# A change to a kernel

A Trainium2 kernel in Tile. Each change is traced through the code before it is run; then its result is given, and at the end why.

## The inputs

From the reference program:

~~~python
D_MODEL = 1024
BATCH = 1
SEQ = 256
DEPTH = 2
GRID_W = 64
CTX_LEN = 256
EPS = 1e-6
N_MOD = 6
A_HEADS = 4
A_HEAD_DIM = 128
A_CHUNK = 128
A_WIDTH = A_HEADS * A_HEAD_DIM
B_HEADS = 4
B_DK = 64
B_DV = 128
B_QK = B_HEADS * B_DK
B_V = B_HEADS * B_DV
B_GATE_RANK = 16
B_GATE_TEMP = 16.0
B_CHUNK = 64
B_COLS = 2 * B_QK + 2 * B_V + 2 * B_GATE_RANK
EVEN_IN = 2 * A_WIDTH + B_COLS
EVEN_OUT = A_WIDTH + B_V
C_HEADS = 16
C_NOPE = 64
C_ROPE = 32
C_VDIM = 64
C_Q_RANK = 256
C_KV_RANK = 256
ODD_SPLITS = (C_Q_RANK, C_KV_RANK, C_ROPE)
ODD_IN = C_Q_RANK + C_KV_RANK + C_ROPE
C_OUT = C_HEADS * C_VDIM
C_SCALE = (C_NOPE + C_ROPE) ** -0.5
Q_BLOCK = 128
ROPE_BASE = 10000.0
FF_HIDDEN = 2816
N_EXPERTS = 8
TOP_K = 2
MOE_HIDDEN = 3584
N_EVEN = (DEPTH + 1) // 2
N_ODD = DEPTH // 2
kernel_name = 'hybrid_dit_gmlp_gla_mla_moe'
~~~

The reference program's inputs, by name, type and shape:

~~~text
x: float32 [1, 256, 1024]
c: float32 [1, 1024]
ctx: float32 [1, 256, 1024]
c_ctx: float32 [1024]
mod_w: float32 [2, 1024, 6144]
mod_b: float32 [2, 6144]
norm_mix_g: float32 [2, 1024]
norm_ffn_g: float32 [2, 1024]
final_g: float32 [1024]
ev_w_in: float32 [1, 1024, 2592]
a_ln_g: float32 [1, 512]
a_ln_b: float32 [1, 512]
a_ws: float32 [1, 4, 128, 128]
a_bs: float32 [1, 4, 128]
b_gate_w: float32 [1, 2, 16, 256]
b_gate_b: float32 [1, 2, 256]
b_norm_g: float32 [1, 128]
ev_w_out: float32 [1, 1024, 1024]
od_w_in: float32 [1, 1024, 544]
c_q_norm_g: float32 [1, 256]
c_w_uq: float32 [1, 256, 1536]
c_kv_norm_g: float32 [1, 256]
c_w_ukv: float32 [1, 256, 2048]
od_w_out: float32 [1, 1024, 1024]
ff_w_gate: float32 [1, 1024, 2816]
ff_w_up: float32 [1, 1024, 2816]
ff_w_down: float32 [1, 2816, 1024]
moe_router: float32 [1, 1024, 8]
moe_w_gate: float32 [1, 8, 1024, 3584]
moe_w_up: float32 [1, 8, 1024, 3584]
moe_w_down: float32 [1, 8, 3584, 1024]
~~~

## The kernel

This version passes the check below. Parts that the changes do not touch are left out, as marked.

~~~python
import numpy as np
from contextlib import ExitStack
import concourse.bass as bass
import concourse.tile as tile
from concourse import mybir
from concourse.masks import make_identity
from concourse._compat import with_exitstack
F = mybir.dt.float32
R = mybir.dt.float32r
I32 = mybir.dt.int32
AF = mybir.ActivationFunctionType
OP = mybir.AluOpType
AX = mybir.AxisListType
P = 128
D = 1024
T = 512
NCTX = 256
KD = D // P
EPS = 1e-6
FF = 2816
E = 8
HID = 3584
HEADS = 16
SCALE = 96.0 ** -0.5
BIG = 1.0e4
C_MODB = 0
C_NMIX = 96
C_NFFN = 112
C_C = 128
C_CCTX = 136
C_FIN = 144
C_GATEB = 152
C_BNORM = 156
C_QN = 157
C_KVN = 159
NCOL = 161
STREAMS = ((0, slice(0, NCTX)), (1, slice(NCTX, T)))
LAT = ((1, slice(0, T - NCTX)),)
@with_exitstack
def hybrid_kernel(ctx: ExitStack, tc: tile.TileContext, A, out, dbg=None, stop=None):
    nc = tc.nc
    v, s, g, pe, sy = nc.vector, nc.scalar, nc.gpsimd, nc.tensor, nc.sync
    cp = ctx.enter_context(tc.tile_pool(name="cp", bufs=1))
    sp = ctx.enter_context(tc.tile_pool(name="sp", bufs=4))
    pools = {"c": cp, "h": ctx.enter_context(tc.tile_pool(name="h", bufs=8))}
    def phase(psum, **tags):
        if "stack" in pools:
            pools["stack"].close()
        st = pools["stack"] = ExitStack()
        for tag, n in psum.items():
            pools[tag] = st.enter_context(tc.tile_pool(name="p_" + tag, bufs=n, space=bass.MemoryType.PSUM))
        for tag, n in tags.items():
            pools[tag] = st.enter_context(tc.tile_pool(name="p_" + tag, bufs=n))
    ctx.callback(lambda: pools["stack"].close())
    def C(shape, name, dt=F):
        return pools["c"].tile(shape, dt, tag=name, name=name)
    def U(name, dt=F, tag="u", n=512):
        return pools[tag].tile([P, n], dt, tag=tag, name=name)
    def HL(name):
        return U(name + "_h", R, "hi", 2048), U(name + "_l", R, "lo", 2048)
    def PS(name, tag="ps"):
        return pools[tag].tile([P, 512], F, tag=tag, name=name)
    def f(t):
        return t.bitcast(F)
    def raw(src, name):
        t = U(name, F, "w", 2048)
        n = 1
        for d in src.shape[1:]:
            n *= d
        tv = t[:, :n]
        if len(src.shape) == 3:
            tv = tv.rearrange("p (k n) -> p k n", k=src.shape[1])
        sy.dma_start(tv, src)
        return t, n
    def piece(src, name):
        t, n = raw(src, name)
        hi, lo = HL(name)
        s.activation(hi[:, :n], t[:, :n], AF.Copy)
        v.tensor_sub(lo[:, :n], t[:, :n], f(hi[:, :n]))
        k = src.shape[1]
        return (hi[:, :n].rearrange("p (k n) -> p k n", k=k),
                lo[:, :n].rearrange("p (k n) -> p k n", k=k))
    def rows(src, k):
        return src.rearrange("(k p) n -> p k n", p=P)
    def split(hi, lo, src):
        s.activation(hi, src, AF.Copy)
        v.tensor_sub(lo, src, f(hi))
    def mm3(o, pairs, start=True, stop=True):
        n = len(pairs)
        for i, (lh, ll, rh, rl) in enumerate(pairs):
            pe.matmul(o, lh, rh, start=start and i == 0, stop=False)
            pe.matmul(o, lh, rl, start=False, stop=False)
            pe.matmul(o, ll, rh, start=False, stop=stop and i == n - 1)
    phase(dict(ps=3, pg=3, px=2), w=3, hi=2, lo=2, n=16, g=14, ya=4, u=6, kz=2, qz=4, sm=2, S=4, e=4)
    cols = C([P, NCOL], "cols")
    sy.dma_start(cols, A["cols"])
    ident = C([P, P], "ident")
    make_identity(nc, ident)
    ones = C([P, P], "ones")
    g.memset(ones, 1.0)
# ... lines 101 to 108 left out
    def load_h():
        hs = []
        for k in range(KD):
            t = U(f"h{k}", tag="h")
            sy.dma_start(t, A["hT"][k * P:(k + 1) * P, :])
            hs.append(t)
        return hs
    mc = [C([P, 48, 2], f"mc{l}") for l in range(2)]
    amix = [C([P, KD, 2], f"am{l}") for l in range(2)]
    affn = [C([P, KD, 2], f"af{l}") for l in range(2)]
    def mod_steps(l, G):
        ps = PS(f"mod{l}{G}", "px")
        for k in range(KD):
            w, _ = raw(A["mod_w"][l, k * P:(k + 1) * P, 2048 * G:2048 * (G + 1)], f"mw{l}{G}{k}")
            for j in range(4):
                pe.matmul(ps[32 * j:32 * j + 32, :], cond[:, k, :], w[:, 512 * j:512 * (j + 1)],
                          start=(k == 0), stop=(k == KD - 1))
            if k < KD - 1:
                yield
        ev = U(f"mev{l}{G}")
        v.tensor_copy(ev, ps)
        pt = PS(f"mt{l}{G}", "px")
        for i in range(4):
            pe.transpose(pt[:, i * P:(i + 1) * P], ev[:, i * P:(i + 1) * P], ident)
        src = pt.rearrange("p (i j x) -> p j i x", i=4, j=4)
        b0 = C_MODB + 48 * l + 16 * G
        for st in range(2):
            v.tensor_add(mc[l][:, 16 * G:16 * (G + 1), st].rearrange("p (j i) -> p j i", j=4),
                         src[:, :, :, st],
                         cols[:, b0:b0 + 16].rearrange("p (j i) -> p j i", j=4))
        if G == 0:
            for st in range(2):
                v.scalar_tensor_tensor(amix[l][:, :, st], mc[l][:, 8:16, st], 1.0,
                                       cols[:, C_NMIX + 8 * l:C_NMIX + 8 * l + 8], op0=OP.add, op1=OP.mult)
        if G == 2:
            for st in range(2):
                v.scalar_tensor_tensor(affn[l][:, :, st], mc[l][:, 32:40, st], 1.0,
                                       cols[:, C_NFFN + 8 * l:C_NFFN + 8 * l + 8], op0=OP.add, op1=OP.mult)
        yield
    background = []
    def step(n=1):
        for _ in range(n):
            while background:
                if next(background[0], "end") != "end":
                    break
                background.pop(0)
    def drain():
        while background:
            step()
    def square_sum(tiles, W, name):
        acc = None
        for k, t in enumerate(tiles):
            q = U(f"{name}sq{k}")
            s.activation(q[:, :W], t, AF.Square)
            if acc is not None:
                v.tensor_add(q[:, :W], q[:, :W], acc[:, :W])
            acc = q
        return acc
    def rstd_cols(accs, W, n, name):
        nt = W // P
        ps = PS(name + "ss", "px")
        for i, acc in enumerate(accs):
            for x in range(nt):
                c = nt * i + x
                pe.matmul(ps[:, c:c + 1], acc[:, x * P:(x + 1) * P], ones[:, 0:1], start=True, stop=True)
        r = sp.tile([P, 16], F, tag="rstd", name=name + "r")
        m = nt * len(accs)
        s.activation(r[:, :m], ps[:, :m], AF.Sqrt, bias=epsc, scale=1.0 / n)
        v.reciprocal(r[:, :m], r[:, :m])
        return r
    def spread(r, c0, W, name):
        ps = PS(name + "b", "px")
        for x in range(W // P):
            dg = sp.tile([P, P], F, tag="diag", name=f"{name}d{x}")
            v.tensor_scalar(dg, ident, r[:, c0 + x:c0 + x + 1], None, op0=OP.mult)
            pe.matmul(ps[:, x * P:(x + 1) * P], ones, dg, start=True, stop=True)
        return ps
    def rstd_of(tiles, W, n, name):
        return spread(rstd_cols([square_sum(tiles, W, name)], W, n, name), 0, W, name)
    def norm_mod(hs, W, streams, a, mcl, sh, name, sq=None):
        sq = sq or square_sum(hs, W, name)
        r = spread(rstd_cols([sq], W, D, name), 0, W, name)
        his, los, ts = [], [], []
        def low(k):
            for st, sl in streams:
                v.scalar_tensor_tensor(los[k][:, sl], ts[k][:, sl], mcl[:, sh + k, st:st + 1], f(his[k][:, sl]),
                                       op0=OP.add, op1=OP.subtract)
        for k in range(KD):
            t = U(f"{name}t{k}")
            hi, lo = U(f"{name}h{k}", R, "n"), U(f"{name}l{k}", R, "n")
            for st, sl in streams:
                v.scalar_tensor_tensor(t[:, sl], hs[k][:, sl], a[:, k, st:st + 1], r[:, sl],
                                       op0=OP.mult, op1=OP.mult)
                s.activation(hi[:, sl], t[:, sl], AF.Identity, bias=mcl[:, sh + k, st:st + 1])
            his.append(hi)
            los.append(lo)
            ts.append(t)
            if k:
                low(k - 1)
        low(KD - 1)
        return his, los
    def residual(k, ps, mcl, gi, streams, hs):
        for st, sl in streams:
            v.scalar_tensor_tensor(hs[k][:, sl], ps[:, sl], mcl[:, gi + k, st:st + 1], hs[k][:, sl],
                                   op0=OP.mult, op1=OP.add)
    w_in = A["ev_w_in"][0]
    def w_in_piece(c0, n, name):
        return piece(rows(w_in[:, c0:c0 + n], KD), name)
    first = mod_steps(0, 0)
    for _ in range(4):
        next(first)
    h = load_h()
    sq = square_sum(h, T, "n0")
    for _ in first:
        pass
    wgf = w_in_piece(2464, 128, "wgf")
    wk = w_in_piece(1280, 256, "wk")
    background += [mod_steps(0, 1), mod_steps(0, 2)]
    nh, nl = norm_mod(h, T, STREAMS, amix[0], mc[0], 0, "n0", sq)
    def proj_T(c0, n, name, pre=None):
        for j in range(0, n, 256):
            m = min(256, n - j)
            wh, wl = pre or w_in_piece(c0 + j, m, f"{name}{j}")
            step(2)
            for cc in range(0, m, P):
                ps = PS(f"{name}ps{j + cc}")
                mm3(ps, [(wh[:, k, cc:cc + P], wl[:, k, cc:cc + P], nh[k], nl[k]) for k in range(KD)])
                yield (j + cc) // P, ps
    def proj_tok(c0, name):
        for j in range(2):
            wh, wl = w_in_piece(c0 + 256 * j, 256, f"{name}{j}")
            step(2)
            for tp in range(2):
                ps = PS(f"{name}ps{j}{tp}")
                for t in range(2):
                    tt = slice((2 * tp + t) * P, (2 * tp + t + 1) * P)
                    o = ps[:, 256 * t:256 * (t + 1)]
                    mm3(o, [(nh[k][:, tt], nl[k][:, tt], wh[:, k], wl[:, k]) for k in range(KD)])
                    yield 2 * tp + t, slice(256 * j, 256 * (j + 1)), o
# ... lines 248 to 250 left out
        mf = U(f"mf{d}")
# ... lines 252 to 266 left out
    qz = {}
# ... lines 268 to 271 left out
    sm = []
# ... lines 273 to 276 left out
    for _, ps in proj_T(2464, 128, "gf", wgf):
        s.activation(gft, ps, AF.Copy)
    DP = [(d, p) for d in range(2) for p in range(2)]
    z4, a4 = U("z4", F, "kz", 2048), U("a4", F, "kz", 2048)
    for i, (d, p) in enumerate(DP):
        ps = PS(f"lg{d}{p}", "pg")
# ... lines 283 to 297 left out
    for p, ps in proj_T(1280, 256, "kx", wk):
        kt[p] = U(f"k{p}", tag="g")
        s.activation(kt[p], ps, AF.Copy)
    for p, ps in proj_T(1024, 256, "qx"):
# ... lines 302 to 304 left out
    for t, cc, ps in proj_tok(1536, "vx"):
        s.activation(vt[t][:, cc], ps, AF.Copy)
    kz = U("kz", tag="kz", n=2048)
    g.memset(kz, 0.0)
    ots = []
    for p in range(2):
        ki, S = {}, {}
        for d in range(2):
# ... lines 313 to 321 left out
            decay = sp.tile([P, 8], F, tag="decay", name=f"dec{d}{p}")
# ... lines 323 to 382 left out
    for hd, ps in proj_T(2048, 512, "rx"):
# ... lines 384 to 392 left out
    for t, nm in ((lng, "a_ln_g"), (lnb, "a_ln_b"), (bsb, "a_bs")):
# ... lines 394 to 400 left out
    for t, cc, ps in proj_tok(512, "zv"):
# ... lines 402 to 412 left out
    for hd, ps in proj_T(0, 512, "ux"):
# ... lines 414 to 425 left out
    yh, yl = [], []
# ... lines 427 to 430 left out
    if dbg:
        dbg("yh", [f(t) for t in yh])
    def out_proj(w, xh, xl, W, mcl, gi, streams, hs, name):
        for j in range(4):
            wh, wl = piece(rows(w[:, 256 * j:256 * (j + 1)], KD), f"{name}{j}")
            for cc in range(2):
                ps = PS(f"{name}p{j}{cc}")
                mm3(ps[:, :W], [(wh[:, k, P * cc:P * (cc + 1)], wl[:, k, P * cc:P * (cc + 1)],
                                 xh[k][:, :W], xl[k][:, :W]) for k in range(KD)])
                residual(2 * j + cc, ps, mcl, gi, streams, hs)
    h = load_h()
    out_proj(A["ev_w_out"][0], yh, yl, T, mc[0], 16, STREAMS, h, "wo")
    if dbg:
        dbg("h_mix0", h)
    if stop == "mix0":
        return
    phase(dict(ps=6, px=2), w=5, hi=3, lo=3, n=16, u=16)
    def ff_piece(i, which):
        return piece(rows(A["ff_w_" + which][0, :, 256 * i:256 * (i + 1)], KD), f"f{which}{i}")
    pre = [ff_piece(0, "gate"), ff_piece(0, "up")]
    nh, nl = norm_mod(h, T, STREAMS, affn[0], mc[0], 24, "m0")
    NF = FF // 256
    def ff_down(i, act):
        wh, wl = piece(A["ff_w_down"][0, 256 * i:256 * (i + 1), :].rearrange("(f p) d -> p f d", p=P), f"fd{i}")
        for k in range(KD):
            ps = PS(f"fdp{i}{k}")
            cc = slice(k * P, (k + 1) * P)
            mm3(ps, [(wh[:, j, cc], wl[:, j, cc], act[j][0], act[j][1]) for j in range(2)])
            residual(k, ps, mc[0], 40, STREAMS, h)
    prev = None
    background += [mod_steps(1, 0), mod_steps(1, 1), mod_steps(1, 2)]
    for i in range(NF):
# ... lines 463 to 467 left out
        for j in range(2):
# ... lines 469 to 474 left out
            v.tensor_mul(a, a, pu)
            ah, al = U(f"fh{i}{j}", R), U(f"fl{i}{j}", R)
            split(ah, al, a)
            act.append((ah, al))
        if prev is not None:
            ff_down(*prev)
# ... lines 481 to 485 left out
        dbg("h_ff0", h)
    if stop == "ff0":
        return
    phase(dict(ps=3, sc=2, pt=2, px=1), w=3, hi=2, lo=2, n=16, u=5, o=8, vv=10, kh=5, ph=7, pr=4, lr=9)
    hl = [t[:, NCTX:] for t in h]
    NQ = T - NCTX
    w_in1 = A["od_w_in"][0]
    def swap(dst, src):
        for a in range(2):
            g.tensor_copy(dst[..., :, a, :], src[..., :, 1 - a, :])
    wckv = piece(rows(w_in1[:, 256:512], KD), "wckv")
    zero = U("zero")
# ... lines 498 to 506 left out
    for x in (krh, krl):
        swap(x[:, :, 96:128].rearrange("p k (g a c) -> p k g a c", g=2, a=2),
             f(x[:, :, 64:96]).rearrange("p k (g a c) -> p k g a c", g=2, a=2))
    rope = U("rope", tag="lr")
    sy.dma_start(rope[64:128, :], A["rope"])
    nh, nl = norm_mod(h, T, STREAMS, amix[1], mc[1], 0, "n1")
    def low_rank(w, gcol, W, off, name):
        wh, wl = w
        raws = []
        for cc in range(2):
            ps = PS(f"{name}p{cc}")
            mm3(ps[:, :W], [(wh[:, k, P * cc:P * (cc + 1)], wl[:, k, P * cc:P * (cc + 1)],
                             nh[k][:, off:], nl[k][:, off:]) for k in range(KD)])
            x = U(f"{name}x{cc}")
            s.activation(x[:, :W], ps[:, :W], AF.Copy)
            raws.append(x)
        r = rstd_of([x[:, :W] for x in raws], W, 256, name + "n")
        res = []
        for cc in range(2):
            x = raws[cc]
            v.scalar_tensor_tensor(x[:, :W], x[:, :W], cols[:, gcol + cc:gcol + cc + 1], r[:, :W],
                                   op0=OP.mult, op1=OP.mult)
            if W * cc % 512 == 0:
                hi, lo = U(f"{name}h{cc}", R, "lr"), U(f"{name}l{cc}", R, "lr")
            ws = slice(W * cc % 512, W * cc % 512 + W)
            split(hi[:, ws], lo[:, ws], x[:, :W])
            res.append((hi[:, ws], lo[:, ws]))
        return res
# ... lines 535 to 537 left out
    ps = PS("krp")
# ... lines 539 to 545 left out
    def two(ap):
        return ap[:, None, NCTX:].to_broadcast([ap.shape[0], 2, NQ])
# ... lines 548 to 561 left out
        for pr in range(4):
# ... lines 563 to 577 left out
    def up_weights(half):
        t, n = raw(rows(A["c_w_ukv"][0, :, 1024 * half:1024 * (half + 1)], 2), f"wkv{half}")
        tv = t.rearrange("p (k h s c) -> p k s h c", k=2, h=8, s=2)
        eh, el = [x.rearrange("p (k s h c) -> p k s h c", k=2, s=2, h=8) for x in HL(f"wkv{half}")]
        for k in range(2):
            s.activation(eh[:, k], tv[:, k], AF.Copy)
            v.tensor_sub(el[:, k], tv[:, k], f(eh[:, k]))
        return eh, el
    def values(half, eh, el):
        vs = []
        for tt in range(4):
            ps = PS(f"vp{half}{tt}")
            sl = slice(tt * P, (tt + 1) * P)
            mm3(ps, [(ckv[k][0][:, sl], ckv[k][1][:, sl], eh[:, k, 1], el[:, k, 1]) for k in range(2)])
            vh, vl = U(f"vh{half}{tt}", R, "vv"), U(f"vl{half}{tt}", R, "vv")
            split(vh, vl, ps)
            vs.append((vh, vl))
        return vs
    def scores(half, pr, Q, eh, el):
        ps = PS(f"kp{half}{pr}")
# ... lines 598 to 600 left out
        for j in range(2):
# ... lines 602 to 605 left out
            for qq in range(2):
# ... lines 607 to 610 left out
                mx = sp.tile([P, 1], F, tag="mx", name="mx" + nm)
# ... lines 612 to 614 left out
                sm_ = sp.tile([P, 1], F, tag="sum", name="sum" + nm)
                s.activation(e, sc, AF.Exp, bias=mx, scale=SCALE, accum_out=sm_)
                dg = sp.tile([P, P], F, tag="diag", name="dg" + nm)
# ... lines 618 to 620 left out
        return res
    def attend(half, pr, probs, vs, oh, ol):
        pts = []
        for j in range(2):
# ... lines 625 to 654 left out
    for half in range(2):
        eh, el = up_weights(half)
        vs = None
        for pr in range(4):
            probs = scores(half, pr, qs[half][pr], eh, el)
            if prev is not None:
                attend(*prev)
            if vs is None:
                vs = values(half, eh, el)
            prev = (half, pr, probs, vs, oh[4 * half + pr], ol[4 * half + pr])
    attend(*prev)
    out_proj(A["od_w_out"][0], oh, ol, NQ, mc[1], 16, LAT, hl, "wo1")
    if dbg:
        dbg("h_mix1", h)
    if stop == "mix1":
        return
    phase(dict(ps=6, px=2), w=6, hi=3, lo=3, u=40)
    pools["c"] = pools["stack"].enter_context(tc.tile_pool(name="cm", bufs=1))
    wg, wu, wd = A["moe_w_gate"], A["moe_w_up"], A["moe_w_down"]
    NB = HID // 512
    XC = 32
    def up_piece(w, e, b, half, name):
        src = w[0, e, 512 * half:512 * (half + 1), 512 * b:512 * (b + 1)]
        if len(src.shape) == 3:
            return src.rearrange("a (k p) n -> p (a k) n", p=P)
        return src.rearrange("(k p) n -> p k n", p=P)
    def down_piece(e, r0):
        src = wd[0, e, r0:r0 + 256, :]
        if len(src.shape) == 3:
            return src.rearrange("a (k p) n -> p (a k) n", p=P)
        return src.rearrange("(k p) n -> p k n", p=P)
    def split_piece(t, n, k, name):
        hi, lo = HL(name)
        s.activation(hi[:, :n], t[:, :n], AF.Copy)
        v.tensor_sub(lo[:, :n], t[:, :n], f(hi[:, :n]))
        return [x[:, :n].rearrange("p (k n) -> p k n", k=k) for x in (t, hi, lo)]
    r = rstd_of(hl, NQ, D, "m1")
    mf = []
    for k in range(KD):
        t = U(f"mf{k}")
        v.scalar_tensor_tensor(t[:, :NQ], hl[k], affn[1][:, k, 1:2], r[:, :NQ], op0=OP.mult, op1=OP.mult)
        s.activation(t[:, :NQ], t[:, :NQ], AF.Identity, bias=mc[1][:, 24 + k, 1:2])
        mf.append(t)
    rw = C([P, KD, E], "rw")
    sy.dma_start(rw, A["moe_router"][0].rearrange("(k p) e -> p k e", p=P))
    def iota_of(shape, name, pattern, base=0, mult=0):
        t = C(shape, name)
        g.iota(t, pattern=pattern, base=base, channel_multiplier=mult, allow_small_or_imprecise_dtypes=True)
        return t
    iota = iota_of([P, 2 * P], "iota", [[1, 2 * P]])
    iotax = iota_of([P, 4, XC], "iotax", [[0, 4], [1, XC]], base=P)
    ie = iota_of([P, E], "ie", [[1, E]])
    pref = iota_of([P, 2, E], "pref", [[0, 2], [-1, E]], base=8)
    tri = C([P, P], "tri")
    g.memset(tri, 1.0)
    g.affine_select(tri, tri, pattern=[[1, P]], compare_op=OP.is_gt, fill=0.0, base=0, channel_multiplier=-1)
    quarter = C([P, 4], "quarter")
    g.memset(quarter, 0.0)
    for q in range(4):
        g.memset(quarter[32 * q:32 * q + 32, q:q + 1], 1.0)
    lg = C([P, 2, E], "lg")
    ps = PS("rlog")
    for tt in range(2):
        for k in range(KD):
            pe.matmul(ps[:, E * tt:E * (tt + 1)], mf[k][:, tt * P:(tt + 1) * P], rw[:, k],
                      start=(k == 0), stop=(k == KD - 1))
    v.tensor_copy(lg.rearrange("p t e -> p (t e)"), ps[:, :2 * E])
    def bc(x, shape):
        return x.to_broadcast(shape)
    oneh, top = [], []
    for r_ in range(2):
        mx = C([P, 2, 1], f"top{r_}")
        v.reduce_max(mx[:, :, 0], lg, axis=AX.X)
        eq = C([P, 2, E], f"oh{r_}")
        v.tensor_tensor(eq, lg, bc(mx, [P, 2, E]), op=OP.is_equal)
        v.tensor_mul(eq, eq, pref)
        one = C([P, 2, 1], f"first{r_}")
        v.reduce_max(one[:, :, 0], eq, axis=AX.X)
        v.tensor_tensor(eq, pref, bc(one, [P, 2, E]), op=OP.is_equal)
        if r_ == 0:
            v.scalar_tensor_tensor(lg, eq, -3.0e38, lg, op0=OP.mult, op1=OP.add)
        oneh.append(eq)
        top.append(mx)
    sel = C([P, 2, E], "sel")
    v.tensor_add(sel, oneh[0], oneh[1])
    ps = PS("rank")
    pe.matmul(ps[:, 0:E], tri, sel[:, 0], start=True, stop=True)
    pe.matmul(ps[:, E:2 * E], tri, sel[:, 1], start=True, stop=False)
    pe.matmul(ps[:, E:2 * E], ones, sel[:, 0], start=False, stop=True)
    pe.matmul(ps[:, 2 * E:3 * E], ones, sel[:, 0], start=True, stop=False)
    pe.matmul(ps[:, 2 * E:3 * E], ones, sel[:, 1], start=False, stop=True)
    rg = C([P, 2, 2, E], "rg")
    rank, gates = rg[:, 0], rg[:, 1]
    v.tensor_scalar(rank, sel, -BIG, BIG, op0=OP.mult, op1=OP.add)
    v.tensor_add(rank, rank, ps[:, :2 * E].rearrange("p (t e) -> p t e", t=2))
    e2 = C([P, 2, 1], "e2")
    v.tensor_sub(e2, top[1], top[0])
    s.activation(e2, e2, AF.Exp)
    w1 = C([P, 2, 1], "w1")
    v.tensor_scalar(w1, e2, 1.0, None, op0=OP.add)
    v.reciprocal(w1, w1)
    v.tensor_mul(e2, e2, w1)
    v.tensor_tensor(gates, oneh[0], bc(w1, [P, 2, E]), op=OP.mult)
    gt2 = C([P, 2, E], "gt2")
    v.tensor_tensor(gt2, oneh[1], bc(e2, [P, 2, E]), op=OP.mult)
    v.tensor_add(gates, gates, gt2)
    NO = E - 1
    cnt, key = C([P, E], "cnt"), C([P, E], "key")
    v.tensor_copy(cnt, ps[:, 2 * E:3 * E])
    v.scalar_tensor_tensor(key, cnt, 8.0, ie, op0=OP.mult, op1=OP.subtract)
    v.memset(key[:, 0:1], -100.0)
    gtr, pos = C([P, E, E], "gtr"), C([P, E], "pos")
    v.tensor_tensor(gtr, bc(key[:, None, :], [P, E, E]), bc(key[:, :, None], [P, E, E]), op=OP.is_gt)
    v.reduce_sum(pos, gtr, axis=AX.X)
    oho = C([P, NO, E], "oho")
    v.tensor_tensor(oho, bc(pos[:, None, :], [P, NO, E]), bc(ie[:, :NO, None], [P, NO, E]), op=OP.is_equal)
    pick = C([P, NO, E], "pick")
    idx, cnts = C([P, NO], "idx"), C([P, NO], "cnts")
    for src, dst in ((ie, idx), (cnt, cnts)):
        v.tensor_tensor(pick, oho, bc(src[:, None, :], [P, NO, E]), op=OP.mult)
        v.reduce_sum(dst, pick, axis=AX.X)
    idxi = C([P, NO], "idxi", I32)
    v.tensor_copy(idxi, idx)
    rgo = C([P, 2, 2, NO], "rgo")
    for x in range(2):
        for tt in range(2):
            v.tensor_tensor(pick, oho, bc(rg[:, x, tt][:, None, :], [P, NO, E]), op=OP.mult)
            v.reduce_sum(rgo[:, x, tt], pick, axis=AX.X)
    lens, over = C([P, 4], "lens"), C([P, 5], "over")
    v.tensor_copy(lens[:, 0:1], cnt[:, 0:1])
    v.tensor_copy(lens[:, 2:4], cnts[:, 1:3])
    v.tensor_scalar(lens[:, 1:2], cnts[:, 0:1], -float(XC), None, op0=OP.add)
    v.tensor_scalar(over[:, 0:4], lens, float(P), None, op0=OP.is_gt)
    v.reduce_max(over[:, 4:5], over[:, 0:4], axis=AX.X)
    overi = C([P, 5], "overi", I32)
    v.tensor_copy(overi, over)
    mth, mtl = [[None] * 2 for _ in range(2)], [[None] * 2 for _ in range(2)]
    for tt in range(2):
        for half in range(2):
            pt = PS(f"mtp{tt}{half}")
            for x in range(4):
                pe.transpose(pt[:, x * P:(x + 1) * P], mf[4 * half + x][:, tt * P:(tt + 1) * P], ident)
            a, b = U(f"mth{tt}{half}", R), U(f"mtl{tt}{half}", R)
            split(a, b, pt)
            mth[half][tt], mtl[half][tt] = a, b
    def select(rk, gt, s0, name, more=False):
        def one(places, nm):
            st = U(nm + "s", R)
            sl = [st[:, tt * P:(tt + 1) * P] for tt in range(2)]
            pt = PS(nm + "st", "px")
            for tt in range(2):
                v.tensor_scalar(sl[tt], places, rk[tt], None, op0=OP.is_equal)
                pe.transpose(pt[:, tt * P:(tt + 1) * P], f(sl[tt]), ident)
            for tt in range(2):
                pe.matmul(pt[:, NQ:NQ + 1], f(sl[tt]), gt[tt], start=(tt == 0), stop=(tt == 1))
            gs = sp.tile([P, 1], F, tag="gs", name=nm + "gs")
            v.tensor_copy(gs, pt[:, NQ:NQ + 1])
            return sl, pt, gs
        sl, pt, gs = one(iota[:, s0:s0 + P], name)
        slT = U(name + "sT", R)
        v.tensor_copy(slT[:, :NQ], pt[:, :NQ])
        res = dict(sl=sl, slT=slT, gs=gs, name=name, more=more)
        if more:
            sx, pt, gsx = one(iotax.rearrange("p a b -> p (a b)"), name + "x")
            sxT = []
            for q in range(4):
                if q % 2 == 0:
                    t = U(f"{name}sxT{q}", R)
                sxT.append(t[:, NQ * (q % 2):NQ * (q % 2 + 1)])
                v.tensor_scalar(sxT[q], pt[:, :NQ], quarter[:, q:q + 1], None, op0=OP.mult)
            res.update(sx=sx, sxT=sxT, gsx=gsx)
        return res
    def gather(ga):
        name, sl = ga["name"], ga["sl"]
        xh, xl = ga["x"] = [], []
        for half in range(2):
            for src, dst, nm in ((mth, xh, "xh"), (mtl, xl, "xl")):
                ps = PS(f"{name}{nm}p{half}", "px")
                for x in range(4):
                    for tt in range(2):
                        pe.matmul(ps[:, x * P:(x + 1) * P], src[half][tt][:, x * P:(x + 1) * P], sl[tt],
                                  start=(tt == 0), stop=(tt == 1))
                t = U(f"{name}{nm}{half}", R)
                if nm == "xh":
                    s.activation(t, ps, AF.Copy)
                else:
                    v.tensor_copy(t, ps)
                dst.extend(t[:, x * P:(x + 1) * P] for x in range(4))
        if ga["more"]:
            ps = PS(name + "xx", "px")
            for k in range(KD):
                for i in range(4):
                    src = (mth, mtl)[i // 2][k // 4][i % 2]
                    pe.matmul(ps[:, XC * k:XC * (k + 1)], src[:, (k % 4) * P:(k % 4 + 1) * P],
                              ga["sx"][i % 2][:, :XC], start=(i == 0), stop=(i == 3))
            ga["xx"] = U(name + "xxs")
            v.tensor_copy(ga["xx"][:, :XC * KD], ps[:, :XC * KD])
        return ga
    def quarters(o, lhs, w, first, last):
        for q in range(4):
            pe.matmul(o[32 * q:32 * q + 32], lhs, w[q], start=first, stop=last)
    def expert(e, ga, between={}):
        (xh, xl), name, more = ga["x"], ga["name"], ga["more"]
        py = [PS(f"{name}y{x}") for x in range(2)]
        if more:
            xx, pyx = ga["xx"], PS(name + "yx")
        def down(b, ah, al, ax):
            for half in range(2):
                raw_, n = raw(down_piece(e, 512 * b + 256 * half), f"{name}d{b}{half}")
                wf, wh, wl = split_piece(raw_, n, 2, f"{name}d{b}{half}")
                for j in range(2):
                    c = 2 * half + j
                    cs = slice(c * P, (c + 1) * P)
                    first, last = b == 0 and c == 0, b == NB - 1 and c == 3
                    for x in range(2):
                        xs = slice(512 * x, 512 * (x + 1))
                        mm3(py[x], [(ah[:, cs], al[:, cs], wh[:, j, xs], wl[:, j, xs])], start=first, stop=last)
                    if more:
                        quarters(pyx[:, :NQ], ax[:, XC * c:XC * (c + 1)],
                                 [wf[:, j, 256 * q:256 * (q + 1)] for q in range(4)], first, last)
        prev = None
        for b in range(NB):
# ... lines 877 to 879 left out
            if more:
                px = PS(f"{name}px{b}")
            for i, (w, nm) in enumerate(((wg, "g"), (wu, "u"))):
                ps = PS(f"{name}{nm}p{b}")
                for half in range(2):
                    raw_, n = raw(up_piece(w, e, b, half, nm), f"{name}{nm}{b}{half}")
                    wf, wh, wl = split_piece(raw_, n, 4, f"{name}{nm}{b}{half}")
                    mm3(ps, [(xh[4 * half + k], xl[4 * half + k], wh[:, k], wl[:, k]) for k in range(4)],
                        start=(half == 0), stop=(half == 1))
                    if more:
                        for k in range(4):
                            kk = 4 * half + k
                            quarters(px[:, P * i:P * (i + 1)], xx[:, XC * kk:XC * (kk + 1)],
                                     [wf[:, k, P * q:P * (q + 1)] for q in range(4)], kk == 0, kk == KD - 1)
                pss.append(ps)
            a = U(f"{name}a{b}")
            s.activation(a, pss[0], AF.Silu)
            v.tensor_mul(a, a, pss[1])
            ax = None
            if more:
                a2 = U(f"{name}a2{b}")
                s.activation(a2[:, :P], px[:, :P], AF.Silu)
                v.tensor_mul(a2[:, :P], a2[:, :P], px[:, P:2 * P])
            if prev is not None:
                down(*prev)
            pt = PS(f"{name}at{b}")
            for x in range(4):
                pe.transpose(pt[:, x * P:(x + 1) * P], a[:, x * P:(x + 1) * P], ident)
            ah, al = U(f"{name}ah{b}", R), U(f"{name}al{b}", R)
            split(ah, al, pt)
            if more:
                pt = PS(f"{name}xt{b}")
                pe.transpose(pt[:, :P], a2[:, :P], ident)
                ax = U(f"{name}ax{b}")
                v.tensor_copy(ax[:, :P], pt[:, :P])
            prev = (b, ah, al, ax)
        down(*prev)
        yh_, yl_ = [], []
        for x in range(2):
            y = U(f"{name}yf{x}")
            v.tensor_scalar(y, py[x], ga["gs"], None, op0=OP.mult)
            a, b = U(f"{name}yh{x}", R), U(f"{name}yl{x}", R)
            split(a, b, y)
            yh_.append(a)
            yl_.append(b)
        if more:
            y = U(f"{name}yfx")
            v.tensor_scalar(y[:, :NQ], pyx[:, :NQ], ga["gsx"], None, op0=OP.mult)
            yxh, yxl = U(f"{name}yxh", R), U(f"{name}yxl", R)
            split(yxh[:, :NQ], yxl[:, :NQ], y[:, :NQ])
        ga["y"] = yh_, yl_
        if more:
            ga["yx"] = yxh, yxl
    def scatter(ga):
        (yh_, yl_), slT, name, more = ga["y"], ga["slT"], ga["name"], ga["more"]
        if more:
            (yxh, yxl), sxT = ga["yx"], ga["sxT"]
        for k in range(KD):
            ps = PS(f"{name}sc{k}", "px")
            cs = slice((k % 4) * P, (k % 4 + 1) * P)
            ops = [(yh_[k // 4][:, cs], slT[:, :NQ]), (yl_[k // 4][:, cs], slT[:, :NQ])]
            if more:
                cx = slice((k % 2) * P, (k % 2 + 1) * P)
                ops += [(yxh[:, cx], sxT[k // 2]), (yxl[:, cx], sxT[k // 2])]
            for i, (l_, r_) in enumerate(ops):
                pe.matmul(ps[:, :NQ], l_, r_, start=(i == 0), stop=(i == len(ops) - 1))
            residual(k, ps, mc[1], 40, LAT, hl)
    def columns(i):
        src, c = (rg, 0) if i == 0 else (rgo, i - 1)
        return [[src[:, x, tt, c:c + 1] for tt in range(2)] for x in range(2)]
    gat = {0: gather(select(*columns(0), 0, "e0"))}
    for i in range(E):
        if i == 0:
            er = 0
        else:
            er = bass.ds(nc.values_load(idxi[0:1, i - 1:i], engines=(mybir.EngineType.SP,), min_val=1, max_val=E - 1,
                                        skip_runtime_bounds_check_because="it is a sum of one of 1 .. 7"), 1)
        between = {}
# ... lines 958 to 960 left out
            def ahead():
                gat[i + 1] = select(*columns(i + 1), 0, f"e{i + 1}", more=(i == 0))
# ... lines 963 to 966 left out
    some = nc.values_load(overi[0:1, 4:5], min_val=0, max_val=1)
    with tc.If(some == 1):
        cre = C([P, 2, 2, 4], "cre")
        cidx = C([P, 4], "cidx", I32)
        v.tensor_copy(cre[:, :, :, 1:4], rgo[:, :, :, 0:3])
        v.tensor_copy(cre[:, :, :, 0:1], rg[:, :, :, 0:1])
        v.tensor_scalar(cre[:, 0, :, 1:2], cre[:, 0, :, 1:2], -float(XC), None, op0=OP.add)
        v.memset(cidx, 0)
        v.tensor_copy(cidx[:, 1:4], idxi[:, 0:3])
        with tc.For_i(0, 4, 1) as i:
            cur = C([P, 2, 2, 1], "cur")
            for x in range(2):
                v.tensor_copy(cur[:, x], cre[:, x, :, bass.ds(i, 1)])
            er = nc.values_load(cidx[0:1, bass.ds(i, 1)], engines=(mybir.EngineType.SP,), min_val=0, max_val=E - 1,
                                skip_runtime_bounds_check_because="it is 0 or a sum of one of 1 .. 7")
            ga = gather(select([cur[:, 0, tt] for tt in range(2)], [cur[:, 1, tt] for tt in range(2)], P, "x"))
            expert(bass.ds(er, 1), ga)
            scatter(ga)
    r = rstd_of(hl, NQ, D, "fin")
    for k in range(KD):
        t = U(f"out{k}")
        v.scalar_tensor_tensor(t[:, :NQ], hl[k], cols[:, C_FIN + k:C_FIN + k + 1], r[:, :NQ],
                               op0=OP.mult, op1=OP.mult)
        sy.dma_start(out[k * P:(k + 1) * P, :], t[:, :NQ])
def _rope_table():
    pos = np.arange(T - NCTX)
    inv = (10000.0 ** (-np.arange(0, 16, 2, dtype=np.float32) / np.float32(16))).astype(np.float32)
    tab = np.zeros((64, T), np.float32)
    tab[:32] = 1.0
    for grp, p in enumerate((pos // 64, pos % 64)):
        ang = (p.astype(np.float32)[None, :] * inv[:, None]).astype(np.float32)
        r0 = 16 * grp
# ... lines 999 to 1003 left out
_DIRECT = ["mod_w", "a_ln_g", "a_ln_b", "a_bs", "b_gate_w", "ev_w_in", "ev_w_out", "od_w_in", "c_w_uq",
           "c_w_ukv", "od_w_out", "ff_w_gate", "ff_w_up", "ff_w_down", "moe_router", "moe_w_gate",
           "moe_w_up", "moe_w_down"]
def _layout(inputs):
    a = {n: np.ascontiguousarray(inputs[n]) for n in _DIRECT}
    a["hT"] = np.ascontiguousarray(np.concatenate([np.asarray(inputs["ctx"])[0].T, np.asarray(inputs["x"])[0].T], axis=1))
    a["wsT"] = np.ascontiguousarray(np.swapaxes(np.asarray(inputs["a_ws"])[0], 1, 2))
    vecs = ["mod_b", "norm_mix_g", "norm_ffn_g", "c", "c_ctx", "final_g", "b_gate_b", "b_norm_g", "c_q_norm_g", "c_kv_norm_g"]
    a["cols"] = np.ascontiguousarray(np.concatenate([np.asarray(inputs[n]).reshape(-1, P) for n in vecs], axis=0).T)
    a["rope"] = _rope_table()
    return a
def kernel(**inputs):
# ... lines 1016 to 1020 left out
    for name, a in _layout(inputs).items():
        arrays[f"in_{name}_dram"] = a
        aps[name] = nc.dram_tensor(f"in_{name}_dram", a.shape, mybir.dt.from_np(a.dtype), kind="ExternalInput").ap()
    out = nc.dram_tensor("out_0_dram", (D, T - NCTX), F, kind="ExternalOutput").ap()
# ... lines 1025 to 1030 left out
~~~

## The check

Each version is built for the chip and then run in the instruction-level simulator with its race detector on. The run must end, and the outputs must be finite and agree with the reference within bounds. A version can fail by a data race, a semaphore race, a deadlock, NaN or inf, wrong values, a read of memory that it has not written, or a refusal by the build. The simulator fills memory that was never written with NaN and refuses most reads of bytes that still belong to an earlier tile. Tile gives a tile its slot at its first write; tiles of one tag take their slots in the order in which the code first writes them, while other ready work may be reordered; a deadlock over slots is found when the kernel is built. The race detector takes semaphore waits and drains, with what follows from them, as order. Queue order serves between TensorE's matmuls and transposes, except in the row-tile case below; on another engine it does not order a compute instruction's write after an earlier compute instruction's read, whatever the distance. It also counts as data races, when nothing orders them, two engines on one PSUM bank and 32-partition quadrant, reads included; two matmuls from different row tiles of one tiling mode into one bank and quadrant; and two Pool instructions in which different Q7 cores both read or both write the same 16 partitions, the cores being counted from each operand's start partition. A wait on an engine's compute instruction covers its earlier compute instructions. Most reads of SBUF or PSUM bytes last written under another tensor's name are refused, padding included.

## Change 1, to the kernel above

~~~diff
--- before.py
+++ after.py
@@ -91,7 +91,7 @@
             pe.matmul(o, lh, rh, start=start and i == 0, stop=False)
             pe.matmul(o, lh, rl, start=False, stop=False)
             pe.matmul(o, ll, rh, start=False, stop=stop and i == n - 1)
-    phase(dict(ps=3, pg=3, px=2), w=3, hi=2, lo=2, n=16, g=14, ya=4, u=6, kz=2, qz=4, sm=2, S=4, e=4)
+    phase(dict(ps=3, pg=3, px=2), w=3, hi=2, lo=2, u=6, n=16, g=14, ya=4, kz=2, qz=4, sm=2, S=4, e=4)
     cols = C([P, NCOL], "cols")
     sy.dma_start(cols, A["cols"])
     ident = C([P, P], "ident")
@@ -155,11 +155,13 @@
     def drain():
         while background:
             step()
-    def square_sum(tiles, W, name):
+    def square_sum(tiles, W, name, tag="u"):
         acc = None
         for k, t in enumerate(tiles):
-            q = U(f"{name}sq{k}")
+            q = U(f"{name}sq{k}", tag=tag)
             s.activation(q[:, :W], t, AF.Square)
+            if k == len(tiles) - 3:
+                s.activation(sp.tile([P, 1], F, tag="junk", name=name + "junk"), q[:, 0:1], AF.Sqrt)
             if acc is not None:
                 v.tensor_add(q[:, :W], q[:, :W], acc[:, :W])
             acc = q
@@ -183,11 +185,10 @@
             v.tensor_scalar(dg, ident, r[:, c0 + x:c0 + x + 1], None, op0=OP.mult)
             pe.matmul(ps[:, x * P:(x + 1) * P], ones, dg, start=True, stop=True)
         return ps
-    def rstd_of(tiles, W, n, name):
-        return spread(rstd_cols([square_sum(tiles, W, name)], W, n, name), 0, W, name)
-    def norm_mod(hs, W, streams, a, mcl, sh, name, sq=None):
-        sq = sq or square_sum(hs, W, name)
-        r = spread(rstd_cols([sq], W, D, name), 0, W, name)
+    def rstd_of(tiles, W, n, name, tag="u"):
+        return spread(rstd_cols([square_sum(tiles, W, name, tag)], W, n, name), 0, W, name)
+    def norm_mod(hs, W, streams, a, mcl, sh, name, r):
+        r = spread(r, 0, W, name)
         his, los, ts = [], [], []
         def low(k):
             for st, sl in streams:
@@ -218,13 +219,13 @@
     for _ in range(4):
         next(first)
     h = load_h()
-    sq = square_sum(h, T, "n0")
+    r = rstd_cols([square_sum(h, T, "n0")], T, D, "n0")
     for _ in first:
         pass
     wgf = w_in_piece(2464, 128, "wgf")
     wk = w_in_piece(1280, 256, "wk")
     background += [mod_steps(0, 1), mod_steps(0, 2)]
-    nh, nl = norm_mod(h, T, STREAMS, amix[0], mc[0], 0, "n0", sq)
+    nh, nl = norm_mod(h, T, STREAMS, amix[0], mc[0], 0, "n0", r)
     def proj_T(c0, n, name, pre=None):
         for j in range(0, n, 256):
             m = min(256, n - j)
@@ -444,11 +445,12 @@
         dbg("h_mix0", h)
     if stop == "mix0":
         return
-    phase(dict(ps=6, px=2), w=5, hi=3, lo=3, n=16, u=16)
+    r = rstd_cols([square_sum(h, T, "m0")], T, D, "m0")
+    phase(dict(ps=6, px=2), n=16, u=28, w=5, hi=3, lo=3)
     def ff_piece(i, which):
         return piece(rows(A["ff_w_" + which][0, :, 256 * i:256 * (i + 1)], KD), f"f{which}{i}")
     pre = [ff_piece(0, "gate"), ff_piece(0, "up")]
-    nh, nl = norm_mod(h, T, STREAMS, affn[0], mc[0], 24, "m0")
+    nh, nl = norm_mod(h, T, STREAMS, affn[0], mc[0], 24, "m0", r)
     NF = FF // 256
     def ff_down(i, act):
         wh, wl = piece(A["ff_w_down"][0, 256 * i:256 * (i + 1), :].rearrange("(f p) d -> p f d", p=P), f"fd{i}")
@@ -486,7 +488,8 @@
         dbg("h_ff0", h)
     if stop == "ff0":
         return
-    phase(dict(ps=3, sc=2, pt=2, px=1), w=3, hi=2, lo=2, n=16, u=5, o=8, vv=10, kh=5, ph=7, pr=4, lr=9)
+    r = rstd_cols([square_sum(h, T, "n1")], T, D, "n1")
+    phase(dict(ps=3, sc=2, pt=2, px=1), hi=2, lo=2, n=16, w=3, vv=10, kh=5, ph=7, pr=4, lr=9, u=5, o=8)
     hl = [t[:, NCTX:] for t in h]
     NQ = T - NCTX
     w_in1 = A["od_w_in"][0]
@@ -509,7 +512,7 @@
              f(x[:, :, 64:96]).rearrange("p k (g a c) -> p k g a c", g=2, a=2))
     rope = U("rope", tag="lr")
     sy.dma_start(rope[64:128, :], A["rope"])
-    nh, nl = norm_mod(h, T, STREAMS, amix[1], mc[1], 0, "n1")
+    nh, nl = norm_mod(h, T, STREAMS, amix[1], mc[1], 0, "n1", r)
     def low_rank(w, gcol, W, off, name):
         wh, wl = w
         raws = []
@@ -668,7 +671,8 @@
         dbg("h_mix1", h)
     if stop == "mix1":
         return
-    phase(dict(ps=6, px=2), w=6, hi=3, lo=3, u=40)
+    r = rstd_cols([square_sum(hl, NQ, "m1")], NQ, D, "m1")
+    phase(dict(ps=4, py=2, px=2), hi=3, lo=3, x=9, a=7, w=7, mt=8, s=7, y=6)
     pools["c"] = pools["stack"].enter_context(tc.tile_pool(name="cm", bufs=1))
     wg, wu, wd = A["moe_w_gate"], A["moe_w_up"], A["moe_w_down"]
     NB = HID // 512
@@ -688,10 +692,10 @@
         s.activation(hi[:, :n], t[:, :n], AF.Copy)
         v.tensor_sub(lo[:, :n], t[:, :n], f(hi[:, :n]))
         return [x[:, :n].rearrange("p (k n) -> p k n", k=k) for x in (t, hi, lo)]
-    r = rstd_of(hl, NQ, D, "m1")
+    r = spread(r, 0, NQ, "m1")
     mf = []
     for k in range(KD):
-        t = U(f"mf{k}")
+        t = U(f"mf{k}", tag="x")
         v.scalar_tensor_tensor(t[:, :NQ], hl[k], affn[1][:, k, 1:2], r[:, :NQ], op0=OP.mult, op1=OP.mult)
         s.activation(t[:, :NQ], t[:, :NQ], AF.Identity, bias=mc[1][:, 24 + k, 1:2])
         mf.append(t)
@@ -712,13 +716,25 @@
     g.memset(quarter, 0.0)
     for q in range(4):
         g.memset(quarter[32 * q:32 * q + 32, q:q + 1], 1.0)
+    ps = PS("rlog")
+    for k in range(KD):
+        pe.matmul(ps[:E, :NQ], rw[:, k], mf[k][:, :NQ], start=(k == 0), stop=(k == KD - 1))
+    lgT = C([E, NQ], "lgT")
+    v.tensor_copy(lgT, ps[:E, :NQ])
     lg = C([P, 2, E], "lg")
-    ps = PS("rlog")
+    ps = PS("lgt")
     for tt in range(2):
-        for k in range(KD):
-            pe.matmul(ps[:, E * tt:E * (tt + 1)], mf[k][:, tt * P:(tt + 1) * P], rw[:, k],
-                      start=(k == 0), stop=(k == KD - 1))
+        pe.transpose(ps[:, E * tt:E * (tt + 1)], lgT[:, tt * P:(tt + 1) * P], ident[:E, :E])
     v.tensor_copy(lg.rearrange("p t e -> p (t e)"), ps[:, :2 * E])
+    mth, mtl = [[None] * 2 for _ in range(2)], [[None] * 2 for _ in range(2)]
+    for tt in range(2):
+        for half in range(2):
+            pt = PS(f"mtp{tt}{half}", "px")
+            for x in range(4):
+                pe.transpose(pt[:, x * P:(x + 1) * P], mf[4 * half + x][:, tt * P:(tt + 1) * P], ident)
+            a, b = U(f"mth{tt}{half}", R, "mt"), U(f"mtl{tt}{half}", R, "mt")
+            split(a, b, pt)
+            mth[half][tt], mtl[half][tt] = a, b
     def bc(x, shape):
         return x.to_broadcast(shape)
     oneh, top = [], []
@@ -737,7 +753,7 @@
         top.append(mx)
     sel = C([P, 2, E], "sel")
     v.tensor_add(sel, oneh[0], oneh[1])
-    ps = PS("rank")
+    pcnt = ps = PS("rank")
     pe.matmul(ps[:, 0:E], tri, sel[:, 0], start=True, stop=True)
     pe.matmul(ps[:, E:2 * E], tri, sel[:, 1], start=True, stop=False)
     pe.matmul(ps[:, E:2 * E], ones, sel[:, 0], start=False, stop=True)
@@ -758,48 +774,9 @@
     gt2 = C([P, 2, E], "gt2")
     v.tensor_tensor(gt2, oneh[1], bc(e2, [P, 2, E]), op=OP.mult)
     v.tensor_add(gates, gates, gt2)
-    NO = E - 1
-    cnt, key = C([P, E], "cnt"), C([P, E], "key")
-    v.tensor_copy(cnt, ps[:, 2 * E:3 * E])
-    v.scalar_tensor_tensor(key, cnt, 8.0, ie, op0=OP.mult, op1=OP.subtract)
-    v.memset(key[:, 0:1], -100.0)
-    gtr, pos = C([P, E, E], "gtr"), C([P, E], "pos")
-    v.tensor_tensor(gtr, bc(key[:, None, :], [P, E, E]), bc(key[:, :, None], [P, E, E]), op=OP.is_gt)
-    v.reduce_sum(pos, gtr, axis=AX.X)
-    oho = C([P, NO, E], "oho")
-    v.tensor_tensor(oho, bc(pos[:, None, :], [P, NO, E]), bc(ie[:, :NO, None], [P, NO, E]), op=OP.is_equal)
-    pick = C([P, NO, E], "pick")
-    idx, cnts = C([P, NO], "idx"), C([P, NO], "cnts")
-    for src, dst in ((ie, idx), (cnt, cnts)):
-        v.tensor_tensor(pick, oho, bc(src[:, None, :], [P, NO, E]), op=OP.mult)
-        v.reduce_sum(dst, pick, axis=AX.X)
-    idxi = C([P, NO], "idxi", I32)
-    v.tensor_copy(idxi, idx)
-    rgo = C([P, 2, 2, NO], "rgo")
-    for x in range(2):
-        for tt in range(2):
-            v.tensor_tensor(pick, oho, bc(rg[:, x, tt][:, None, :], [P, NO, E]), op=OP.mult)
-            v.reduce_sum(rgo[:, x, tt], pick, axis=AX.X)
-    lens, over = C([P, 4], "lens"), C([P, 5], "over")
-    v.tensor_copy(lens[:, 0:1], cnt[:, 0:1])
-    v.tensor_copy(lens[:, 2:4], cnts[:, 1:3])
-    v.tensor_scalar(lens[:, 1:2], cnts[:, 0:1], -float(XC), None, op0=OP.add)
-    v.tensor_scalar(over[:, 0:4], lens, float(P), None, op0=OP.is_gt)
-    v.reduce_max(over[:, 4:5], over[:, 0:4], axis=AX.X)
-    overi = C([P, 5], "overi", I32)
-    v.tensor_copy(overi, over)
-    mth, mtl = [[None] * 2 for _ in range(2)], [[None] * 2 for _ in range(2)]
-    for tt in range(2):
-        for half in range(2):
-            pt = PS(f"mtp{tt}{half}")
-            for x in range(4):
-                pe.transpose(pt[:, x * P:(x + 1) * P], mf[4 * half + x][:, tt * P:(tt + 1) * P], ident)
-            a, b = U(f"mth{tt}{half}", R), U(f"mtl{tt}{half}", R)
-            split(a, b, pt)
-            mth[half][tt], mtl[half][tt] = a, b
     def select(rk, gt, s0, name, more=False):
         def one(places, nm):
-            st = U(nm + "s", R)
+            st = U(nm + "s", R, "s")
             sl = [st[:, tt * P:(tt + 1) * P] for tt in range(2)]
             pt = PS(nm + "st", "px")
             for tt in range(2):
@@ -811,7 +788,7 @@
             v.tensor_copy(gs, pt[:, NQ:NQ + 1])
             return sl, pt, gs
         sl, pt, gs = one(iota[:, s0:s0 + P], name)
-        slT = U(name + "sT", R)
+        slT = U(name + "sT", R, "s")
         v.tensor_copy(slT[:, :NQ], pt[:, :NQ])
         res = dict(sl=sl, slT=slT, gs=gs, name=name, more=more)
         if more:
@@ -819,7 +796,7 @@
             sxT = []
             for q in range(4):
                 if q % 2 == 0:
-                    t = U(f"{name}sxT{q}", R)
+                    t = U(f"{name}sxT{q}", R, "s")
                 sxT.append(t[:, NQ * (q % 2):NQ * (q % 2 + 1)])
                 v.tensor_scalar(sxT[q], pt[:, :NQ], quarter[:, q:q + 1], None, op0=OP.mult)
             res.update(sx=sx, sxT=sxT, gsx=gsx)
@@ -834,7 +811,7 @@
                     for tt in range(2):
                         pe.matmul(ps[:, x * P:(x + 1) * P], src[half][tt][:, x * P:(x + 1) * P], sl[tt],
                                   start=(tt == 0), stop=(tt == 1))
-                t = U(f"{name}{nm}{half}", R)
+                t = U(f"{name}{nm}{half}", R, "x")
                 if nm == "xh":
                     s.activation(t, ps, AF.Copy)
                 else:
@@ -847,7 +824,7 @@
                     src = (mth, mtl)[i // 2][k // 4][i % 2]
                     pe.matmul(ps[:, XC * k:XC * (k + 1)], src[:, (k % 4) * P:(k % 4 + 1) * P],
                               ga["sx"][i % 2][:, :XC], start=(i == 0), stop=(i == 3))
-            ga["xx"] = U(name + "xxs")
+            ga["xx"] = U(name + "xxs", tag="x")
             v.tensor_copy(ga["xx"][:, :XC * KD], ps[:, :XC * KD])
         return ga
     def quarters(o, lhs, w, first, last):
@@ -855,7 +832,7 @@
             pe.matmul(o[32 * q:32 * q + 32], lhs, w[q], start=first, stop=last)
     def expert(e, ga, between={}):
         (xh, xl), name, more = ga["x"], ga["name"], ga["more"]
-        py = [PS(f"{name}y{x}") for x in range(2)]
+        py = [PS(f"{name}y{x}", "py") for x in range(2)]
         if more:
             xx, pyx = ga["xx"], PS(name + "yx")
         def down(b, ah, al, ax):
@@ -892,40 +869,40 @@
                             quarters(px[:, P * i:P * (i + 1)], xx[:, XC * kk:XC * (kk + 1)],
                                      [wf[:, k, P * q:P * (q + 1)] for q in range(4)], kk == 0, kk == KD - 1)
                 pss.append(ps)
-            a = U(f"{name}a{b}")
+            a = U(f"{name}a{b}", tag="a")
             s.activation(a, pss[0], AF.Silu)
             v.tensor_mul(a, a, pss[1])
             ax = None
             if more:
-                a2 = U(f"{name}a2{b}")
+                a2 = U(f"{name}a2{b}", tag="a")
                 s.activation(a2[:, :P], px[:, :P], AF.Silu)
                 v.tensor_mul(a2[:, :P], a2[:, :P], px[:, P:2 * P])
             if prev is not None:
                 down(*prev)
-            pt = PS(f"{name}at{b}")
+            pt = PS(f"{name}at{b}", "px")
             for x in range(4):
                 pe.transpose(pt[:, x * P:(x + 1) * P], a[:, x * P:(x + 1) * P], ident)
-            ah, al = U(f"{name}ah{b}", R), U(f"{name}al{b}", R)
+            ah, al = U(f"{name}ah{b}", R, "a"), U(f"{name}al{b}", R, "a")
             split(ah, al, pt)
             if more:
-                pt = PS(f"{name}xt{b}")
+                pt = PS(f"{name}xt{b}", "px")
                 pe.transpose(pt[:, :P], a2[:, :P], ident)
-                ax = U(f"{name}ax{b}")
+                ax = U(f"{name}ax{b}", tag="a")
                 v.tensor_copy(ax[:, :P], pt[:, :P])
             prev = (b, ah, al, ax)
         down(*prev)
         yh_, yl_ = [], []
         for x in range(2):
-            y = U(f"{name}yf{x}")
+            y = U(f"{name}yf{x}", tag="y")
             v.tensor_scalar(y, py[x], ga["gs"], None, op0=OP.mult)
-            a, b = U(f"{name}yh{x}", R), U(f"{name}yl{x}", R)
+            a, b = U(f"{name}yh{x}", R, "y"), U(f"{name}yl{x}", R, "y")
             split(a, b, y)
             yh_.append(a)
             yl_.append(b)
         if more:
-            y = U(f"{name}yfx")
+            y = U(f"{name}yfx", tag="y")
             v.tensor_scalar(y[:, :NQ], pyx[:, :NQ], ga["gsx"], None, op0=OP.mult)
-            yxh, yxl = U(f"{name}yxh", R), U(f"{name}yxl", R)
+            yxh, yxl = U(f"{name}yxh", R, "y"), U(f"{name}yxl", R, "y")
             split(yxh[:, :NQ], yxl[:, :NQ], y[:, :NQ])
         ga["y"] = yh_, yl_
         if more:
@@ -948,6 +925,36 @@
         src, c = (rg, 0) if i == 0 else (rgo, i - 1)
         return [[src[:, x, tt, c:c + 1] for tt in range(2)] for x in range(2)]
     gat = {0: gather(select(*columns(0), 0, "e0"))}
+    NO = E - 1
+    cnt, key = C([P, E], "cnt"), C([P, E], "key")
+    v.tensor_copy(cnt, pcnt[:, 2 * E:3 * E])
+    v.scalar_tensor_tensor(key, cnt, 8.0, ie, op0=OP.mult, op1=OP.subtract)
+    v.memset(key[:, 0:1], -100.0)
+    gtr, pos = C([P, E, E], "gtr"), C([P, E], "pos")
+    v.tensor_tensor(gtr, bc(key[:, None, :], [P, E, E]), bc(key[:, :, None], [P, E, E]), op=OP.is_gt)
+    v.reduce_sum(pos, gtr, axis=AX.X)
+    oho = C([P, NO, E], "oho")
+    v.tensor_tensor(oho, bc(pos[:, None, :], [P, NO, E]), bc(ie[:, :NO, None], [P, NO, E]), op=OP.is_equal)
+    pick = C([P, NO, E], "pick")
+    idx, cnts = C([P, NO], "idx"), C([P, NO], "cnts")
+    for src, dst in ((ie, idx), (cnt, cnts)):
+        v.tensor_tensor(pick, oho, bc(src[:, None, :], [P, NO, E]), op=OP.mult)
+        v.reduce_sum(dst, pick, axis=AX.X)
+    idxi = C([P, NO], "idxi", I32)
+    v.tensor_copy(idxi, idx)
+    rgo = C([P, 2, 2, NO], "rgo")
+    for x in range(2):
+        for tt in range(2):
+            v.tensor_tensor(pick, oho, bc(rg[:, x, tt][:, None, :], [P, NO, E]), op=OP.mult)
+            v.reduce_sum(rgo[:, x, tt], pick, axis=AX.X)
+    lens, over = C([P, 4], "lens"), C([P, 5], "over")
+    v.tensor_copy(lens[:, 0:1], cnt[:, 0:1])
+    v.tensor_copy(lens[:, 2:4], cnts[:, 1:3])
+    v.tensor_scalar(lens[:, 1:2], cnts[:, 0:1], -float(XC), None, op0=OP.add)
+    v.tensor_scalar(over[:, 0:4], lens, float(P), None, op0=OP.is_gt)
+    v.reduce_max(over[:, 4:5], over[:, 0:4], axis=AX.X)
+    overi = C([P, 5], "overi", I32)
+    v.tensor_copy(overi, over)
     for i in range(E):
         if i == 0:
             er = 0
@@ -982,9 +989,9 @@
             ga = gather(select([cur[:, 0, tt] for tt in range(2)], [cur[:, 1, tt] for tt in range(2)], P, "x"))
             expert(bass.ds(er, 1), ga)
             scatter(ga)
-    r = rstd_of(hl, NQ, D, "fin")
+    r = rstd_of(hl, NQ, D, "fin", "x")
     for k in range(KD):
-        t = U(f"out{k}")
+        t = U(f"out{k}", tag="a")
         v.scalar_tensor_tensor(t[:, :NQ], hl[k], cols[:, C_FIN + k:C_FIN + k + 1], r[:, :NQ],
                                op0=OP.mult, op1=OP.mult)
         sy.dma_start(out[k * P:(k + 1) * P, :], t[:, :NQ])
~~~

### Trace

1. Inventory, in the diff's order.
   - Phase 1: `u=6` moves ahead of `n=16`; counts are unchanged.
   - `square_sum`: a tag argument, plus a one-column `AF.Sqrt` into a new `sp` tag `junk` when `k == len(tiles) - 3`.
   - `rstd_of` takes a tag. `norm_mod` takes the `r` columns in place of `sq`.
   - n0: `rstd_cols` now runs before `first` is exhausted (tag `px`).
   - m0, n1, m1: square sum and `rstd_cols` run in the old phase's pools, before `phase(...)`.
   - Phase 2: `u=28`. Phase 3: reordered only. MoE phase: `ps=4, py=2, px=2`, with `u=40` replaced by `x=9, a=7, s=7, mt=8, y=6` and `w=7`.
   - Router: logits computed as [8, 256] in PSUM, copied to `lgT`, transposed back to [128, 8] twice.
   - `mth`/`mtl` split earlier, with PSUM tag `px`; `pcnt` keeps the rank bank alive.
   - Expert ordering block moved below the first gather.
   - `select`, `gather`, `expert` and the final norm use the new tags.

2. Junk activation. `q[:, 0:1]` is written by the Square just before, in full width, so the read is of written bytes, and a square has a real root. The following `v.tensor_add(q...)` overwrites that column; Tile tracks that write-after-read and places the wait. With 8 tiles it fires once, at k=5. With 2 tiles (`low_rank`) the index is -1, so never. The `sp` tag has 4 slots of one column. Legal and harmless.

3. n0 order. Does `px=2` suffice with the mod generator open? `mod00` holds one bank, because its matmuls began at the first `next(first)`. `n0ss` takes the second. `mt00` needs a bank, and `n0ss` is freed by the Sqrt into `r`, which needs only the h loads and squares. `mod00` is freed by `v.tensor_copy(ev, ps)`. No cycle. The three `norm_mod` callers all pass `r`.

4. Norms before a phase. For m0, n1 and m1 the tags `u` and `px` exist in the closing phase (`u=6/px=2`, `u=28/px=2`, `u=5/px=1`). The result `r` lies in `sp`, which is never closed. The chain keeps two or three `u` tiles live. `spread` then uses the new phase's `px`. Closed.

5. Space in the MoE phase, in bytes. hi 24576 + lo 24576 + x 18432 + a 14336 + w 57344 + mt 16384 + s 14336 + y 12288 = 182272. The printed `cm` tiles, padded to 32 bytes, come to about 5344, `lgT` included. That makes 187616. Phase 3, at the default 2 KiB per tile: w 24576, hi and lo 32768, n 32768, u 10240, o 16384, vv 20480, kh 10240, ph 14336, pr 8192, lr 18432 = 188416. The MoE phase thus stays below a sum that already fitted beside the same `h`, `cp` and `sp`, as far as the left-out lines use default widths. Phase 2 is 32+56+40+24+24 = 176 KiB, smaller still. PSUM is 4+2+2 = 8 banks.

6. Router operands. `pe.matmul(ps[:E, :NQ], rw[:, k], mf[k][:, :NQ])` has K=128, M=8, N=256, giving 8 partitions at start 0. `lgT` is filled by the copy before the transposes. `pe.transpose` of [8, 128] with `ident[:E, :E]` gives [128, 8], which fills `ps[:, :16]`, all that the copy into `lg` reads. Sound.

7. Tag `x`. Eight `mf` tiles use 8 of 9 slots. Gather e0 needs four: the readers of `mf` (logits, `mtp` transposes) now all stand earlier, so `mf` tiles are released. e0's four plus e1's five (with `xx`) make 9. Fits.

8. Tag `ps` in an expert with `more`. Per block: `gp`, `px{b}`, `up`, plus `pyx` for the whole expert: 4 of 4. At b=2 `gp2` waits for the Silu of block 1, which stands earlier and needs no later matmul. `pcnt` is read into `cnt` before any expert. `py` is written first in `down(0)`, after the previous expert's `v.tensor_scalar(y, py[x], ...)`. No cycle here.

9. Tag `a` with `more`. Five tiles per block, 7 slots. Writes: a0, a2_0, ah0, al0, ax0, a1, a2_1. Then ah1 and al1 take the slots of a0 and a2_0, freed by block 0's transposes; ax1 waits for ah0 or a1, freed by `down(0)` or the `at1` transposes, which precede it. It progresses. In tag `s`, e0 has 2 tiles and e1 has 5 (`s`, `sT`, `xs`, `sxT0`, `sxT2`), filling 7; e0's are freed as e0 is gathered and scattered.

10. Tag `y`, without `more` first. x=0 writes yf0, yh0, yl0; yf0 is released after `v.tensor_sub(lo, src, f(hi))`. x=1 writes yf1, yh1, yl1: peak 2+3 = 5 of 6. Four remain (yh0, yl0, yh1, yl1) for `scatter`. Fits, once the previous expert's scatter has released its own.

11. Tag `y` with `more`. Is this branch built? `ahead` calls `select(..., more=(i == 0))`, so `gat[1]` has `more=True` and expert 1 takes it, as Python control flow. After x=1, four are live. Then `y = U(f"{name}yfx", tag="y")` makes five, and `yxh` makes six. `yxl` is then written by `v.tensor_sub(lo, src, f(hi))`, whose `src` is `yfx` and whose `hi` is `yxh`. So both must still be live at its first write: yh0, yl0, yh1, yl1, yfx, yxh and yxl are seven tiles against `y=6`.

12. Could one of the six be freed before? `yfx` is last read by that very subtraction. `yxh` is read by it and by `scatter`. `yh0` and `yl0` are read by `scatter` for k = 0..3, and `yh1`, `yl1` for k = 4..7. In `scatter`, each k's group also includes `(yxl[:, cx], sxT[k // 2])`, so k=0 cannot finish without `yxl`. Its residual frees its `px` bank only afterwards, and with two `px` banks k=2 cannot begin; the release of `yh0` needs k up to 3. Reordering of ready work therefore does not help: `yxl` waits for a slot whose release waits for `yxl`. Strict slot rotation would be no better, since `yxh`, the eighth tile, would then want `yh0`'s slot.

13. Remaining places. `gat` ordering block: `pcnt` is read before `columns(1)` uses `rgo`, and `idxi` is written before `values_load`. No `U` call printed in the MoE phase still falls on the closed `u` pool; `fin` passes `"x"`, and the out tiles use `a`, 7 slots rotated by the output DMAs. Lines 877-879, 958-960 and 963-966, which place `ahead` and `scatter`, are left out; the seven live tiles of step 11 all belong to one expert, whose scatter needs them, so that placement does not matter.

14. Weighing. One fault was found, and it is independent of timing: expert 1 needs seven `y` slots at once and has six. Slot cycles are found when the kernel is built, before any simulated value or race. No operand refusal was found ahead of it. The forecast is a deadlock over the slots of tag `y`, at the first write of expert 1's `yxl`.

Verdict before the run: it deadlocks (chance of passing: 4 in 100).

### Result

The version deadlocked.

~~~text
DeadlockException: Deadlock detected!
Tile e1yxl_9631 (needed by I-9633, InstTensorTensor from kernel.py::87) is waiting for a slot of tag 'y' of pool 'p_y' (bufs=6); all of that tag's slots are held by e1yfx_9628, e1yh0_9618, e1yh1_9624, e1yl0_9619, e1yl1_9625, e1yxh_9630.
Tile e1sc2_9737 (needed by I-9738, InstMatmult from kernel.py::922) is waiting for a slot of tag 'px' of pool 'p_px' (bufs=2); all of that tag's slots are held by e1sc0_9725, e1sc1_9731.
Tile e2d21_h_10126 (needed by I-10128, InstActivation from kernel.py::692) is waiting for a slot of tag 'hi' of pool 'p_hi' (bufs=3); all of that tag's slots are held by e2d10_h_9986, e2d11_h_10004, e2d20_h_10108.
Tile e2g50_10318 (needed by I-10319, InstDMACopy from kernel.py::73) is waiting for a slot of tag 'w' of pool 'p_w' (bufs=7); all of that tag's slots are held by e2d21_10124, e2d30_10228, e2d31_10246, e2g40_10152, e2g41_10170, e2u40_10189, e2u41_10207.
If the tiles on a line above must be live at the same time, raise bufs= for their tag or give some of them another tag.
  line 1032, in kernel: with _tile.TileContext(nc) as tc:
~~~

## Trying a fix

Step 11 found it: `e1yxl` waits for a slot of `y` (bufs=6) while `e1yfx` and `e1yxh` hold the fifth and sixth beside `yh0`, `yl0`, `yh1`, `yl1`. The scratch `yfx` must leave `y`; tag `a` is idle there, whereas a seventh slot costs 2 KiB.

~~~diff
--- before.py
+++ after.py
@@ -901,5 +901,5 @@
             yl_.append(b)
         if more:
-            y = U(f"{name}yfx", tag="y")
+            y = U(f"{name}yfx", tag="a")
             v.tensor_scalar(y[:, :NQ], pyx[:, :NQ], ga["gsx"], None, op0=OP.mult)
             yxh, yxl = U(f"{name}yxh", R, "y"), U(f"{name}yxl", R, "y")
~~~

Tag `y` then holds `yh0`, `yl0`, `yh1`, `yl1`, `yxh`, `yxl`: six of six, until `scatter` frees them. In tag `a`, `yfx` waits only for tiles that `down(6)` and earlier work release, and expert 2's `a0` follows it. No bytes are added. The waits for `px`, `hi` and `w` likely follow from the first. What remains is a value fault or race hidden behind the deadlock, in the router or the overflow loop. Chance of passing: 86 in 100.

The patched version passed the check.

The run confirms that with `yfx` in tag `a` the build finds slots for expert 1 and the check passes; the patched version was not run on a chip. The patch cures the fault and keeps the slot counts that the change gave to its tags. It gives up spare room: `yfx` now takes its turn in `a` before expert 2's tiles, and `y` is full until expert 1's `scatter`. The printed code shows no further place to mend.

## Why change 1 failed

The rule that decides: at a first write, a tag needs a slot for the new tile, for each tile of the tag that this write still reads, and for each earlier tile whose last use cannot come before this write. A tile whose last use does not depend on the write only makes it wait. It comes from Tile's slots, which are given at the first write and come back only after a tile's last use.

Before the change, these tiles shared the forty slots of `u`, so the wider tail of the `more` branch found room. `y=6` is enough for the experts without `more`, and the tail built for expert 1 went beyond it.

On a chip. The build stops while the instructions are being ordered, so no program exists and nothing reaches a chip.

The trace in hindsight. The forecast was right, and by the real cause; steps 11 and 12 decide the case and hold.

Step 13 rightly set aside the left-out placement of `ahead` and `scatter`, though `scatter` reads only six of its seven tiles: `yfx` is held by the subtraction that writes `yxl`, as step 12 says. The space totals of step 5 rest partly on left-out lines, and the `sp` that it calls the same has gained the four small slots of `junk`; the patched version, with the same counts, settles that the build finds room.

To carry over. When one large pool tag is divided into small ones, count for each new tag the tiles that must be live at once in the widest branch, here `more`, including the source and the high part that the last split still reads, and compare with `bufs`.
